# A change to a kernel

A Trainium2 kernel in raw Bass. Each change is traced through the code before it is run; then its result is given, and at the end why.

## The inputs

From the reference program:

~~~python
D_MODEL = 1024
BATCH = 1
SEQ = 512
DEPTH = 1
N_MEM = 256
D_MIX = D_MODEL
D_A = D_MIX // 4
D_B = D_MIX // 4
D_C = D_MIX // 2
H_A = 4
H_B = 4
H_C = 4
DH_A = D_A // H_A
DH_B = D_B // H_B
DH_C = D_C // H_C
CHUNK = 128
CONV_B = 31
CONV_C = 4
CONV_F = 3
N_XHEADS = 4
DH_X = D_MODEL // N_XHEADS
D_FF = ((8 * D_MODEL // 3 + 255) // 256) * 256
D_IN = 2 * D_A + 2 * D_B + 2 * D_C + 2 * H_C
RMS_EPS = 1e-6
LN_EPS = 1e-5
DEPTH_2 = 2
NSA_HEADS = 8
NSA_KV_GROUPS = 2
NSA_HPG = NSA_HEADS // NSA_KV_GROUPS
NSA_HEAD_DIM = 64
NSA_WIDTH = NSA_HEADS * NSA_HEAD_DIM
NSA_KV_WIDTH = NSA_KV_GROUPS * NSA_HEAD_DIM
NSA_N_KV = 6
CMP_BLOCK = 32
CMP_STRIDE = 16
SEL_BLOCK = 64
SEL_TOP_N = 16
WINDOW = 512
NSA_QBLOCK = 64
POOL_WINDOWS = (2, 4, 8, 16)
POOL_GROUPS = len(POOL_WINDOWS)
POOL_WIDTH = D_MODEL - NSA_WIDTH
POOL_GROUP_DIM = POOL_WIDTH // POOL_GROUPS
A_IN = NSA_WIDTH + NSA_N_KV * NSA_KV_WIDTH + 3 * NSA_HEADS + POOL_WIDTH
GLA_HEADS = 4
GLA_KEY_WIDTH = D_MODEL // 2
def setup_inputs(seed=0):
    out = dict(first_inputs(seed))
    for name, value in second_inputs(seed + 1).items():
        if name != "x":
            out[name + "_2"] = value
    return out
def setup_inputs(seed=0):
    import zlib
    import numpy as np
    out = dict(_drawn_inputs(seed))
    spreads = {}
    factors = {'b_igate': 64.0,
     'ln_a_g': 8.0,
     'ln_a_b': 8.0,
     'conv_b_b': 4.263,
     'gn_b_g': 8.0,
     'gn_b_b': 8.0,
     'conv_c_b': 3.972,
     'hn_c_g': 7.498,
     'skip_c': 8.0,
     'norm_x_g': 8.0,
     'norm_mem_g': 8.0,
     'norm_ffn_g': 4.052,
     'conv_f_b': 5.231,
     'a_cmp_pos_2': 7.066,
     'a_cmp_b1_2': 39.956,
     'c_gate_b_2': 5.258}
    for name, (base, spread) in spreads.items():
        noise = np.random.default_rng([zlib.crc32(name.encode()), seed]).standard_normal(out[name].shape)
        drawn = base * np.exp(spread * noise) if base else spread * noise
        out[name] = __import__('jax').numpy.asarray(drawn.astype(out[name].dtype))
    for name, factor in factors.items():
        out[name] = (out[name] * factor).astype(out[name].dtype)
    return out
~~~

## The kernel

This version passes the check below. Parts that the changes do not touch are left out, as marked.

~~~python
from contextlib import ExitStack
import numpy as np
import concourse.bass as bass
from concourse import mybir
F32 = mybir.dt.float32
F32R = mybir.dt.float32r
BF16 = mybir.dt.bfloat16
ACT = mybir.ActivationFunctionType
ALU = mybir.AluOpType
AX = mybir.AxisListType
P = 128
D = 1024
S = 512
# ... lines 14 to 32 left out
START, END = {}, {}
# ... lines 34 to 37 left out
N_TILES = _at
NORMS = ["mix", "mem", "xat", "ffn", "fin", "ln1a", "ln2a", "ln1b", "ln2b"]
LAYER_NORMS = NORMS[5:]
KEPT = ["ln1a", "ln2a", "ln1b"]
LATE = ["xat", "ffn", "fin"]
BEFORE_STAGE = {"mix": "mix_in", "xat": "xq", "ffn": "glu0", "fin": "nsa_in", "ln1a": "mlp_a", "ln2a": "gla_in",
# ... lines 44 to 80 left out
def weight_stream(i):
# ... lines 82 to 98 left out
    first = len(tiles)
# ... lines 100 to 103 left out
    memory = tiles[first:]
    for at, tile in zip(K_TILE + V_TILE, memory):
        tiles[first + at] = tile
# ... lines 107 to 220 left out
def memory_map(nc):
# ... lines 222 to 257 left out
    end = nc.sbuf_usable_end
# ... lines 259 to 264 left out
    assert e <= end, (e, end)
# ... lines 266 to 278 left out
    assert e <= end
# ... lines 280 to 286 left out
    assert e <= end, (e, end)
# ... lines 288 to 293 left out
    e = fill(arena, [("a_g", [S]), ("q_g", [4, S]), ("k_g", [4, S]), ("v_g", [TB, D]), ("gz", [S]), ("gt", [S]),
                     ("gb", [S]), ("decay", [4, 8]), ("ss_g", [TB]), ("rstd_g", [TB])])
    assert e <= end, (e, end)
    fill(y, [("att_g", [2, TB, P]), ("kd_tok", [2, TB, P]), ("kt_g", [4, S])])
# ... lines 298 to 307 left out
        self.misc = ctx.enter_context(nc.psum_tensor("misc", [P, 4, 512], F32))[:]
# ... lines 309 to 320 left out
    def sem(self, name):
        if name not in self.sems:
            self.sems[name] = self.ctx.enter_context(self.nc.semaphore(name))
        return self.sems[name]
# ... lines 325 to 332 left out
class Parts:
    def __init__(self, first, n, rest):
        self.first, self.n, self.rest = first, n, rest
    def __getitem__(self, at):
        rows, k = at
        return self.first[rows, k] if k < self.n else self.rest[rows, k]
class Own:
    def __init__(self, engine, sem, base=0):
        self.engine, self.sem, self.base, self.n = engine, sem, base, 0
# ... lines 342 to 350 left out
def blk(b, n=P):
    return slice(b * n, (b + 1) * n)
def bf(ap):
    return ap.bitcast(F32)
def tensor_program(pr, pe):
    nc, m, acc, misc, sem = pr.nc, pr.m, pr.acc, pr.misc, pr.sem
    mm, turn = nc.tensor.matmul, nc.tensor.transpose
# ... lines 358 to 378 left out
    def opening_of(t0, first_tile, hi, lo, high, ready, before, kc=KC, also=None, ready_before=None):
# ... lines 380 to 394 left out
    def pair_opening(t0, hi, lo, high, ready, before, alone, free, also=None):
# ... lines 396 to 419 left out
    def tokens(t0, width, hi, lo, blocks, ready=None, beside=None, banks=None):
        per = TILE // width
        tiles = KC // per
        for j in range(tiles):
            pe.wait_ge(sem("weights_split"), t0 + j + 1)
            w_hi, w_lo = (m[w][:, (t0 + j) % RING].rearrange("p k n -> p (k n)") for w in ("w_hi", "w_lo"))
            for b in range(blocks):
                per_bank = 512 // width
                first, final = b % per_bank == 0, b % per_bank == per_bank - 1
                if banks is None:
                    if j == 0 and first:
# ... lines 431 to 434 left out
                for i in range(per):
                    k = j * per + i
                    mm(out, hi[:, k, blk(b)], w_hi[:, blk(i, width)], start=k == 0 and first, stop=False)
# ... lines 438 to 447 left out
        before = chunks_before(norm)
# ... lines 449 to 474 left out
    def sum_features(name, part):
# ... lines 476 to 481 left out
        first = N_TILES if name == LAYER_NORMS[-1] else START[BEFORE_STAGE[name]]
        pe.wait_ge(sem("tile_out"), first)
        mm(misc[:, 0, :], ones, m["h"][:, KC - 1], start=False, stop=True).then_inc(sem("ln_mean"), 1)
        sum_squares(name)
        if first < N_TILES:
            idle_products(4, first % RING)
# ... lines 488 to 532 left out
        bank = pr.values_bank(j // 2)
# ... lines 534 to 612 left out
    for head in range(1, 4):
# ... lines 614 to 703 left out
    def glu_group(g, first=0):
        t0, n, before = START["glu%d" % g], GLU_GROUPS[g], sum(GLU_GROUPS[:g])
        for j in range(first, 2 * n):
# ... lines 707 to 716 left out
    def nsa_tile(j, after=None):
# ... lines 718 to 725 left out
    def compress(first):
        def after(k):
            for at in (first + 2 * k, first + 2 * k + 1):
# ... lines 729 to 797 left out
        bank = misc[:, 2 + tb % 2]
# ... lines 799 to 840 left out
    for g in (2, 3):
        pool_out(g)
    n_values(len(BATCHES) - 1)
    def nsa_opening():
        first = START["nsa_out"]
        slots = [(first + j) % RING for j in range(3)]
        for j in range(3):
            claim(first + j)
        for k in (4, 5, 6, 7, 0, 1, 2, 3):
            if k >= 4:
                pe.wait_ge(sem("pool_high"), k - 3)
            elif k == 0:
                pe.wait_ge(sem("n_y_high"), TB)
            for slot in slots:
                mm(acc[:, slot], m["w_hi"][:, slot, k], y_hi[:, k], start=k == 4, stop=False)
                mm(acc[:, slot], m["w_lo"][:, slot, k], y_hi[:, k], start=False, stop=False)
            if k >= 4:
                pe.wait_ge(sem("n_pool"), k - 3)
            elif k == 0:
                pe.wait_ge(sem("n_y"), TB)
            for slot in slots:
                last = mm(acc[:, slot], m["w_hi"][:, slot, k], y_lo[:, k], start=False, stop=k == 3)
                if k == 3:
                    last.then_inc(sem("tile_done"), 1)
    def normed_stage(name, norm):
        for c in range(3, KC):
            if c == HALF + 1:
                sum_features(norm, 0)
            dense(START[name] + c, (START[name] + c) % RING, y_hi, y_lo)
        sum_features(norm, 1)
    def mlp_group(name, g, norm, high, next_norm=None):
        t0 = g * 16 + START[name]
        opening(t0, START[name], norm)
        for j in range(3, 8):
            dense(t0 + j, (START[name] + j) % RING, x_hi, x_lo)
        opening_of(t0 + 8, START[name] + 8, y_hi, y_lo, high, "tile_out", g * 8, ready_before=t0)
        for c in range(3, KC):
            if next_norm and c == HALF + 1:
                sum_features(next_norm, 0)
            dense(t0 + 8 + c, (START[name] + 8 + c) % RING, y_hi, y_lo)
        if next_norm:
            sum_features(next_norm, 1)
    def mlp(name, norm, high, next_norm):
        with pe.Fori(0, GROUPS - 1) as g:
            mlp_group(name, g, norm, high)
        mlp_group(name, GROUPS - 1, norm, high, next_norm)
    nsa_opening()
    normed_stage("nsa_out", "ln1a")
    mlp("mlp_a", "ln1a", "mlp_a_high", "ln2a")
    stage("gla_in", x_hi, x_lo, 4, norm="ln2a")
    gate_w2 = pr.view("gate_w2").rearrange("p (h n) -> p h n", h=4)
    pe.wait_ge(sem("tile_out"), START["gla_in"] + 1)
    for head in range(4):
        mm(misc[:, head, :], gate_w2[0:16, head], m["a_g"][0:16], start=True, stop=True).then_inc(sem("gla_z"), 1)
        t = START["gla_in"] + 4 + head
        dense(t, t % RING, x_hi, x_lo)
    dense(START["gla_in"] + 8, START["gla_in"] % RING, x_hi, x_lo)
    def r_tile(c, beside=None):
        t = START["gla_in"] + 17 + c
        slot = t % RING
        out = acc[:, 1 - c % 2]
        pe.wait_ge(sem("weights_split"), t + 1)
        pe.wait_ge(sem("tile_out"), START["gla_in"] + (14, 17)[c] if c < 2 else t - 1)
        for k in range(KC):
            mm(out, m["w_hi"][:, slot, k], x_hi[:, k], start=k == 0, stop=False)
            mm(out, m["w_hi"][:, slot, k], x_lo[:, k], start=False, stop=False)
            last = mm(out, m["w_lo"][:, slot, k], x_hi[:, k], start=False, stop=k == KC - 1)
            if k == KC - 1:
                last.then_inc(sem("tile_done"), 1)
            if beside:
                beside(k)
    def gla_scores(head):
        pe.wait_ge(sem("gla_k"), 4)
        if head:
            pe.wait_ge(sem("gla_att"), 2 * head)
            pe.wait_ge(sem("gla_kd"), head)
        for n in range(8):
            last = mm(misc[blk(n % 2, 64), 0, blk(n // 2, 64)], m["kt_g"][:, head, blk(n, 64)],
                      m["q_g"][:, head, blk(n, 64)], start=True, stop=True)
        last.then_inc(sem("gla_scores"), 1)
# ... lines 921 to 938 stand in the diff
        return bank[:, blk(tb % 2, 256)]
    def gla_out(head):
        pe.wait_ge(sem("gla_att"), 2 * head + 2)
        if head == 3:
            pe.wait_ge(sem("gla_kd"), 4)
            pe.wait_ge(sem("gla_state"), 28)
        elif head:
            pe.wait_ge(sem("gla_scaled"), head)
        for tb in range(TB):
            mm(o_bank(head, tb), m["att_g"][:, head % 2, tb], m["v_g"][:, tb, blk(head, 256)], start=tb % 2 == 0, stop=False)
        for tb in range(TB):
            out = o_bank(head, tb)
            for n in (2 * tb, 2 * tb + 1):
                if n:
                    pe.wait_ge(sem("gla_state"), 7 * head + n)
                    last = mm(out[blk(n % 2, 64)], m["q_g"][:, head, blk(n, 64)], m["state"][:, head % 2, n - 1],
                              start=False, stop=tb % 2 == 1)
            last.then_inc(sem("gla_o"), 1)
    def gla_feature(head, e):
        pe.wait_ge(sem("gla_scaled"), head + 1)
        c = 2 * head + e
        if c in (0, 7):
            pe.wait_ge(sem("gla_att"), 8)
        else:
            pe.wait_ge(sem("gla_gained"), c)
        bank = misc[:, c // 7]
        for tb in range(TB):
            last = turn(bank[:, blk(tb)], m["y_tok"][:, tb, blk(e)], ident)
        last.then_inc(sem("gla_y_turned"), 1)
    def feature_beside(head, e, step):
        def beside(k):
            if k == step:
                gla_feature(head, e)
        return beside
# ... lines 973 to 993 stand in the diff
    r_tile(4)
    gla_out(3)
    r_tile(5)
    gla_feature(2, 0)
    r_tile(6, feature_beside(2, 1, 3))
    gla_feature(3, 0)
    r_tile(7, feature_beside(3, 1, 5))
    pe.wait_ge(sem("tile_out"), END["gla_in"] - 1)
    opening_of(START["gla_out"], START["gla_out"], y_hi, y_lo, "gla_high", "gla_y", 0)
    normed_stage("gla_out", "ln1b")
    mlp("mlp_b", "ln1b", "mlp_b_high", "ln2b")
def scalar_program(pr, act):
    nc, m, acc, misc, sem = pr.nc, pr.m, pr.acc, pr.misc, pr.sem
    f = nc.scalar.activation
    z = m["z"]
    own = Own(act, sem("act_step"))
    def out(t, slot, dst, func=ACT.Copy, src=None, **more):
        act.wait_ge(sem("tile_done"), t + 1)
        f(dst, acc[:, slot] if src is None else src, func, **more).then_inc(sem("tile_out"), 1)
    def out_wide(t, last, dst, func=ACT.Copy, src=None):
        act.wait_ge(sem("tile_done"), last + 1)
        f(dst, acc[:, t % RING] if src is None else src, func).then_inc(sem("tile_out"), 1)
    def rsqrt(dst, src, scale, eps, name):
        own.link(f(dst, src, ACT.Ln, bias=eps, scale=scale))
        f(dst, dst, ACT.Exp, scale=-0.5).then_inc(sem(name), 1)
    def square(name, k, src, n=S):
        if k >= 3:
            act.wait_ge(sem("norm_added"), chunks_before(name) + k - 1)
        dst = m["sq"][:, k % 2, 0:n] if k else pr.norm_banks(name, n)[0]
        f(dst, src[:, k], ACT.Square).then_inc(sem("norm_sq"), 1)
    def high_chunks(name, high, keep, chunks=range(KC + 1)):
        before = chunks_before(name)
        for k in chunks:
            if k < KC:
                act.wait_ge(sem("norm_scaled"), scaled_before(name) + k + 1)
                high(k)
            if k and keep:
                act.wait_ge(sem("norm_ready"), before + k)
                keep(k - 1)
    def logs():
        nc.scalar.preload_act_table_set("natural_log_exp_and_others")
    def rms_rstd(name, n=S):
        rstd, summed, _ = pr.norm_banks(name, n)
        act.wait_ge(sem("norm_summed"), NORMS.index(name) + 1)
        rsqrt(rstd, summed, 1.0 / D, RMS_EPS, "norm_rstd")
    def rms_high(name, hi, n=S, chunks=range(KC + 1)):
        banks = pr.norm_banks(name, n)[2]
        def high(k):
            f(hi[:, k], banks[k % 3], ACT.Copy).then_inc(sem("norm_high"), 1)
        high_chunks(name, high, None, chunks)
    def residual_rms(name, t0, gain):
        logs()
        for k in range(KC):
            act.wait_ge(sem("tile_out"), t0 + k + 1)
            if k >= 2:
                act.wait_ge(sem("norm_ready"), chunks_before(name) + k - 1)
            own.link(f(pr.late_bank(k), m["h"][:, k], ACT.Copy, scale=pr.col(gain, k)))
            f(m["x_hi"][:, k], pr.late_bank(k), ACT.Copy).then_inc(sem("norm_high"), 1)
            square(name, k, m["h"])
        act.wait_ge(sem("norm_summed"), NORMS.index(name) + 1)
        rsqrt(m["r_late"], pr.norm_banks(name)[1], 1.0 / D, RMS_EPS, "norm_rstd")
    def residual_ln(name, t0):
        logs()
        i = LAYER_NORMS.index(name)
        for k in range(HALF):
            act.wait_ge(sem("ln_centred"), HALF * i + k + 1)
            square(name, k, m["h"])
        for k in range(HALF, KC):
            act.wait_ge(sem("tile_out"), t0 + k + 1)
            square(name, k, m["h"])
        rstd, _, banks = pr.norm_banks(name)
        act.wait_ge(sem("ln_mean"), 2 * i + 2)
        act.wait_ge(sem("norm_added"), chunks_before(name) + KC - 1)
        f(m["sq"][:, 0], misc[:, 0, :], ACT.Square, scale=1.0 / D).then_inc(sem("ln_mean_sq"), 1)
        act.wait_ge(sem("ln_var"), i + 1)
        rsqrt(rstd, rstd, 1.0, LN_EPS, "norm_rstd")
        bias, at = name[:3] + "_b", KC * (name[3] == "b")
        alpha_b = m["alpha_b"][:, 16 * (name[2] == "2"):]
        def high(k):
            f(m["x_hi"][:, k], banks[k % 3], ACT.Identity, bias=pr.col(bias, at + k)).then_inc(sem("norm_high"), 1)
# ... lines 1074 to 1154 left out
        bank = acc[:, 3]
        f(bank, bank, ACT.Copy, scale=pr.col("hn_c_g", head)).then_inc(sem("cell_gained"), 1)
# ... lines 1157 to 1166 left out
    for head in range(1, 4):
# ... lines 1168 to 1230 left out
        t0, before = START["glu%d" % g], sum(GLU_GROUPS[:g])
# ... lines 1232 to 1352 left out
    def v_out(part):
        t = t0 + 9 + 4 * part
        for b in range(TB):
            if b < TB - 1:
                act.wait_ge(sem("gla_v"), (TB - 1) * part + b + 1)
                f(m["v_g"][:, b, blk(part, 512)], acc[:, (t + b) % RING], ACT.Copy).then_inc(sem("tile_out"), 1)
            else:
                out_wide(t + b, t + 3, m["v_g"][:, b, blk(part, 512)])
# ... lines 1361 to 1377 left out
    def gla_kd(head):
        act.wait_ge(sem("gla_turned"), head + 1)
        if head >= 2:
            act.wait_ge(sem("gla_update"), 7 * head - 7)
        f(m["kd_tok"][:, head % 2], misc[:, 3, :].rearrange("p (b n) -> p b n", b=TB), ACT.Copy).then_inc(sem("gla_kd"), 1)
    def o_bank(head, tb):
        bank = misc[:, 2 + tb // 2] if head == 3 else acc[:, 2 + tb // 2]
# ... lines 1385 to 1396 left out
    gla_kd(0)
    v_out(1)
    r_out(0)
    gla_kd(1)
    r_out(1)
    logs()
    gla_kd(2)
# ... lines 1404 to 1406 left out
    gla_kd(3)
# ... lines 1408 to 1414 left out
    def y_high(first, end):
        act.wait_ge(sem("gla_o"), 16)
        for c in range(first, end):
# ... lines 1418 to 1427 left out
def vector_program(pr, dve):
    nc, m, acc, misc, sem = pr.nc, pr.m, pr.acc, pr.misc, pr.sem
# ... lines 1430 to 1438 left out
        before = chunks_before(name)
# ... lines 1440 to 1448 left out
        before = chunks_before(name)
# ... lines 1450 to 1535 left out
    def take(t, slot, c, first=None):
        dve.wait_ge(sem("tile_out"), t)
        dve.wait_ge(sem("tile_done"), t + 1)
        if first is not None:
            own.link(v.tensor_tensor(first, acc[:, slot], h[:, c], ALU.add))
# ... lines 1541 to 1550 left out
    def stage_add(name):
        def add(k, first=None):
            t = START[name] + k
            take(t, t % RING, k, first)
# ... lines 1555 to 1580 left out
        before = own.n
# ... lines 1582 to 1607 left out
    for head in range(4):
# ... lines 1609 to 1611 left out
    before = own.n
# ... lines 1613 to 1642 left out
    before = own.n - TB
# ... lines 1644 to 1666 left out
        for sb, bank, at, counted in ((0, misc[:, 0], 0, 1), (1, misc[:, 1], 0, 2), (3, misc[:, 1], 3 * P, 2),
                                      (2, acc[:, 2], 0, 3)):
# ... lines 1669 to 1705 left out
        bank = acc[:, 3]
# ... lines 1707 to 1715 left out
    for head in range(1, 4):
# ... lines 1717 to 1778 left out
        t0, before = START["glu%d" % g], sum(GLU_GROUPS[:g])
# ... lines 1780 to 1928 left out
        for g in range(2):
            for i in range(heads):
                prob = m["p_n"][:, b % 3, g, i * n:(i + 1) * n]
                last = v.tensor_scalar(prob, prob, r[:, g, i:i + 1], None, ALU.mult)
            last.then_inc(sem("n_scaled"), 1)
    def n_low(tb):
        dve.wait_ge(sem("n_y_high"), tb + 1)
        v.tensor_tensor(m["y_lo"][:, 0:4, blk(tb)], misc[:, 2 + tb % 2].rearrange("p (j n) -> p j n", j=4),
                        bf(m["y_hi"][:, 0:4, blk(tb)]), ALU.subtract).then_inc(sem("n_y"), 1)
    pool_low(0)
    n_max(0)
    n_max(1)
    n_scale(0)
    dve.wait_ge(sem("cmp_turned"), 2)
    v.tensor_copy(m["pct"][:, 4:8], misc[:, 2, :].rearrange("p (j n) -> p j n", j=4)).then_inc(sem("cmp_pt"), 1)
    n_scale(1)
    pool_order = [(g, k) for g in (2, 3) for k in range(g + 4)]
    for b in range(len(BATCHES)):
        tb, br, c0, heads = BATCHES[b]
        n = heads * (tb + 1) * P
        if b == 0:
            n_max(2)
            pool_low(1)
        elif b < len(BATCHES) - 1:
            n_scale(b + 1)
        if b + 3 < len(BATCHES):
            n_max(b + 3)
        if b < len(pool_order):
            pool_step(*pool_order[b])
        if b and BATCHES[b - 1][0] < tb:
            n_low(tb - 1)
    for g in (2, 3):
        pool_low(g)
    n_low(TB - 1)
    residual_ln("ln1a", START["nsa_out"], stage_add("nsa_out"))
    def mlp(name, norm):
        def up(g):
            for j in range(8):
                t, slot = g * 16 + (START[name] + j), (START[name] + j) % RING
                dve.wait_ge(sem(name + "_relu"), g * 8 + (j + 1))
                v.tensor_tensor(acc[:, slot], acc[:, slot], z[:, slot], ALU.mult).then_inc(sem(name + "_product"), 1)
                dve.wait_ge(sem(name + "_high"), g * 8 + (j + 1))
                v.tensor_tensor(m["y_lo"][:, j], acc[:, slot], bf(m["y_hi"][:, j]), ALU.subtract)\
                    .then_inc(sem("tile_out"), 1)
        def down(g, c, first=None):
            take(g * 16 + (START[name] + 8 + c), (START[name] + 8 + c) % RING, c, first)
        with dve.Fori(0, GROUPS - 1) as g:
            up(g)
            for c in range(KC):
                down(g, c)
        up(GROUPS - 1)
        residual_ln(norm, START[name] + 16 * (GROUPS - 1) + 8, lambda c, first=None: down(GROUPS - 1, c, first))
    mlp("mlp_a", "ln2a")
    t0 = START["gla_in"]
    gz, gt, gb = m["gz"], m["gt"], m["gb"]
    own.mark(v.memset(m["att_g"], 0.0))
    per_chunk = gb.rearrange("p (n c) -> p n c", c=GLA_CHUNK)
    for head in range(4):
        dve.wait_ge(sem("gla_ln"), head + 1)
        own.link(v.scalar_tensor_tensor(gz, gz, 0.0, gt, ALU.min, ALU.subtract))
        v.tensor_tensor_scan(gb, pr.view("keep"), gz, 0.0, ALU.mult, ALU.add).then_inc(sem("gla_b"), 1)
        dve.wait_ge(sem("gla_exp"), 3 * head + 2)
        own.mark(v.tensor_tensor(m["kt_g"][:, head], m["k_g"][:, head], gt, ALU.mult))
        own.mark(v.scalar_tensor_tensor(m["q_g"][:, head], m["q_g"][:, head], float(P) ** -0.5, gz, ALU.mult, ALU.mult))
        own.settle()
        v.tensor_tensor(gz.rearrange("p (n c) -> p n c", c=GLA_CHUNK),
                        per_chunk[:, :, GLA_CHUNK - 1:].to_broadcast([P, 8, GLA_CHUNK]), per_chunk, ALU.subtract)\
            .then_inc(sem("gla_rest"), 1)
        dve.wait_ge(sem("gla_exp"), 3 * head + 3)
        v.tensor_tensor(m["k_g"][:, head], m["k_g"][:, head], gz, ALU.mult).then_inc(sem("gla_k"), 1)
    def gla_local(head):
        dve.wait_ge(sem("gla_scores"), head + 1)
        if head >= 2:
            dve.wait_ge(sem("gla_o"), 4 * head - 4)
        for odd in range(2):
            rows = blk(odd, 64)
            v.tensor_tensor(m["att_g"][rows, head % 2, :, blk(odd, 64)], misc[rows, 0, 0:256].rearrange("p (b n) -> p b n", b=TB),
                            pr.view("gla01")[rows].unsqueeze(1).to_broadcast([64, TB, GLA_CHUNK]), ALU.mult)\
                .then_inc(sem("gla_att"), 1)
    def gla_states(head, first, end):
# ... lines 2009 to 2016 stand in the diff
                dve.wait_ge(sem("gla_state"), i)
                v.scalar_tensor_tensor(state[:, n], state[:, n - 1], m["decay"][:, head, n:n + 1], update,
                                       ALU.mult, ALU.add).then_inc(sem("gla_state"), 1)
    def o_bank(head, tb):
        bank = misc[:, 2 + tb // 2] if head == 3 else acc[:, 2 + tb // 2]
        return bank[:, blk(tb % 2, 256)]
    def gla_scale(head):
        dve.wait_ge(sem("gla_rstd"), head + 1)
        if head:
            dve.wait_ge(sem("gla_y_turned"), 2 * head)
        for tb in range(TB):
            last = v.tensor_scalar(m["y_tok"][:, tb], o_bank(head, tb), m["rstd_g"][:, tb:tb + 1], None, ALU.mult)
            if tb < TB - 1:
                own.mark(last)
        last.then_inc(sem("gla_scaled"), 1)
    def gla_gain(c):
        dve.wait_ge(sem("gla_y_turned"), c + 1)
        dve.wait_ge(sem("tile_out"), t0 + 17 + c + 1)
        v.scalar_tensor_tensor(m["r_g"][c], misc[:, c // 7], pr.col("gla_g", c % 2), m["r_g"][c], ALU.mult, ALU.mult)\
            .then_inc(sem("gla_gained"), 1)
    gla_local(0)
    gla_states(0, 0, 7)
    gla_local(1)
    gla_states(1, 0, 7)
    gla_local(2)
    gla_states(2, 0, 2)
    gla_scale(0)
    gla_states(2, 2, 7)
    gla_local(3)
    gla_gain(0)
    gla_states(3, 0, 1)
    gla_gain(1)
    gla_states(3, 1, 2)
    gla_scale(1)
    gla_states(3, 2, 7)
    gla_gain(2)
    gla_gain(3)
    gla_scale(2)
    gla_gain(4)
    gla_gain(5)
    gla_scale(3)
    def y_low(first, end):
        for c in range(first, end):
            dve.wait_ge(sem("gla_high"), c + 1)
            v.tensor_tensor(m["y_lo"][:, c], m["r_g"][c], bf(m["y_hi"][:, c]), ALU.subtract).then_inc(sem("gla_y"), 1)
    y_low(0, 4)
    gla_gain(6)
    y_low(4, 6)
    gla_gain(7)
    y_low(6, KC)
    residual_ln("ln1b", START["gla_out"], stage_add("gla_out"))
    mlp("mlp_b", "ln2b")
def gpsimd_program(pr, pool):
    nc, m, sem = pr.nc, pr.m, pr.sem
    def split(slot, t, turn):
        pool.wait_ge(sem("weights_in%d" % slot), turn * 16)
        if not isinstance(t, int) or t >= RING:
            pool.wait_ge(sem("tile_done"), t - RING + 1)
        pool.sem_inc(sem("tile_claimed"), 1)
        hi = m["w_hi"][:, slot].rearrange("p k n -> p (k n)")
        nc.gpsimd.tensor_scalar(hi, m["raw"][:, slot], 1.0, 0.0, ALU.mult, ALU.add).then_inc(sem("weights_high"), 1)
        pool.wait_ge(sem("weights_high"), t + 1)
        nc.gpsimd.tensor_tensor(m["w_lo"][:, slot].rearrange("p k n -> p (k n)"), m["raw"][:, slot], bf(hi),
                                ALU.subtract).then_inc(sem("weights_split"), 1)
    for slot in range(RING):
        split(slot, slot, 1)
    with pool.Fori(1, N_TILES // RING) as r:
        for slot in range(RING):
            split(slot, r * RING + slot, r + 1)
    for slot in range(N_TILES % RING):
        split(slot, N_TILES // RING * RING + slot, N_TILES // RING + 1)
def sync_program(pr, sp):
    m, sem, dram = pr.m, pr.sem, pr.dram
    for half in range(2):
        k = blk(half, HALF)
        sp.dma_start(m["h"][:, k], dram["x"][:, k]).then_inc(sem("x_in%d" % half), 16)
    rounds = N_TILES // RING
    stream = dram["weights"][0:rounds * RING].rearrange("(r j) p n -> r j p n", j=RING)
    for slot in range(RING):
        sp.dma_start(m["raw"][:, slot], dram["weights"][slot]).then_inc(sem("weights_in%d" % slot), 16)
# ... lines 2097 to 2150 left out
~~~

## The check

Each version is built for the chip and then run in the instruction-level simulator with its race detector on. The run must end, and the outputs must be finite and agree with the reference within bounds. A version can fail by a data race, a semaphore race, a deadlock, NaN or inf, wrong values, a read of memory that it has not written, or a refusal by the build. The simulator fills memory that was never written with NaN and refuses most reads of bytes that still belong to an earlier tile.

## Change 1, to the kernel above

~~~diff
--- before.py
+++ after.py
@@ -921,18 +921,17 @@
         for tb in range(TB):
             last = turn(misc[:, 3, blk(tb)], m["k_g"][:, head, blk(tb)], ident)
         last.then_inc(sem("gla_turned"), 1)
-    def gla_updates(head):
+    def gla_updates(head, first, end):
+        pe.wait_ge(sem("gla_kd"), head + 1)
+        if head or first:
+            pe.wait_ge(sem("gla_state"), 7 * head + first)
+        for n in range(first, end):
+            mm(misc[:, 1 + n % 2, blk(n % 4 // 2, 256)], m["kd_tok"][blk(n % 2, 64), head % 2, n // 2],
+               m["v_g"][blk(n % 2, 64), n // 2, blk(head, 256)], start=True, stop=True).then_inc(sem("gla_update"), 1)
+    def first_updates(head):
         def beside(k):
-            if k % 2 == 0:
-                return
-            if k == 1:
-                pe.wait_ge(sem("gla_kd"), head + 1)
-            for n in range(k - 1, min(k + 1, 7)):
-                i = 7 * head + n
-                if i >= 2:
-                    pe.wait_ge(sem("gla_state"), i - 1)
-                mm(misc[:, 1 + i % 2, 0:256], m["kd_tok"][blk(n % 2, 64), head % 2, n // 2],
-                   m["v_g"][blk(n % 2, 64), n // 2, blk(head, 256)], start=True, stop=True).then_inc(sem("gla_update"), 1)
+            if k == 2:
+                gla_updates(head, 0, 4)
         return beside
     def o_bank(head, tb):
         bank = misc[:, 2 + tb // 2] if head == 3 else acc[:, 2 + tb // 2]
@@ -973,21 +972,24 @@
     tokens(START["gla_in"] + 9, 512, x_hi, x_lo, TB, "gla_v")
     gla_scores(0)
     tokens(START["gla_in"] + 13, 512, x_hi, x_lo, TB, "gla_v")
-    r_tile(0, gla_updates(0))
+    r_tile(0, first_updates(0))
+    gla_updates(0, 4, 7)
     gla_scores(1)
-    r_tile(1, gla_updates(1))
+    r_tile(1, first_updates(1))
+    gla_updates(1, 4, 7)
     gla_out(0)
     gla_scores(2)
-    r_tile(2, gla_updates(2))
+    r_tile(2, first_updates(2))
+    gla_updates(2, 4, 7)
     gla_scores(3)
     gla_out(1)
     gla_feature(0, 0)
-    last_updates = gla_updates(3)
     def updates_and_feature(k):
         if k == 2:
+            gla_updates(3, 0, 4)
             gla_feature(0, 1)
-        last_updates(k)
     r_tile(3, updates_and_feature)
+    gla_updates(3, 4, 7)
     gla_feature(1, 0)
     gla_out(2)
     gla_feature(1, 1)
@@ -2009,8 +2011,8 @@
         state = m["state"][:, head % 2]
         for n in range(first, end):
             i = 7 * head + n
-            dve.wait_ge(sem("gla_update"), i + 1)
-            update = misc[:, 1 + i % 2, 0:256]
+            dve.wait_ge(sem("gla_update"), 7 * head + (4 if n < 4 else 7))
+            update = misc[:, 1 + n % 2, blk(n % 4 // 2, 256)]
             if n == 0:
                 v.tensor_copy(state[:, 0], update).then_inc(sem("gla_state"), 1)
             else:
~~~

### Trace

1. The diff, hunk by hunk.
- Hunk 1, TensorE: `gla_updates` becomes a batch over `n` in `first..end-1`, with the waits `gla_kd >= head+1` and `gla_state >= 7*head+first`. The output moves from `misc[:, 1 + i % 2, 0:256]` to `misc[:, 1 + n % 2, blk(n % 4 // 2, 256)]`. `first_updates` issues batch 0..3 at `k == 2`.
- Hunk 2, TensorE order: batch 4..6 follows each `r_tile(0..3)`. Head 3's batch 0..3 comes just before `gla_feature(0, 1)`.
- Hunk 3, VectorE `gla_states`: the wait becomes `gla_update >= 7*head + (4 or 7)`, and `update` takes the new address.

2. Addresses. n=0: bank 1, columns 0:256. n=1: bank 2, 0:256. n=2: bank 1, 256:512. n=3: bank 2, 256:512. n=4: bank 1, 0:256. n=5: bank 2, 0:256. n=6: `6 % 4 // 2 = 1`, bank 1, 256:512. Writer and reader use the same expression. Each output is [128, 256] fp32 inside one 512-column bank, and the SBUF operands are unchanged. Counts stay at 7 increments a head, 28 in all, matching `gla_state >= 28` in `gla_out(3)`.

3. Do two row tiles meet in one bank? The operands start at partition `64 * (n % 2)`. The Trainium skill, "PSUM — Partial Sum Buffer", states that writes from different row tiles must not reach one bank at once. Even n (rows 0:64) always goes to bank 1 and odd n (rows 64:128) always to bank 2, so each bank has one row tile within a batch.

4. Does `start=True` for n=2 spoil n=0 in bank 1? The same page states that the first-matmul flag clears the written-bits of the bank, not its data. Every update is a single matmul with `start=True, stop=True`, and VectorE reads the data afterwards. No accumulation group is open in `misc` 1 or 2 then; `r_tile` accumulates in `acc[:, 1 - c % 2]`.

5. VectorE read against TensorE write. Head 0, n=0..3 wait for `gla_update >= 4`: all four matmuls are complete, each increment riding on its matmul. Batch 4..6 waits `gla_state >= 4`, the increments carried by the reads of n=0..3. VectorE n=4..6 wait `>= 7`. Head 1's first batch waits `gla_state >= 7`. Head 3: TensorE waits 21 and 25, VectorE waits 25 and 28. The two engines alternate on banks 1 and 2 and never overlap. Each semaphore has one incrementing engine. For head 0, batch 0..3 has no `gla_state` wait, as `head or first` is 0.

6. Who used the new columns 256:512 before head 0? `mm(misc[:, head, :], gate_w2..., ...)` writes banks 1 and 2 whole. The ScalarE lines that read them are left out. `gla_scores(0)` precedes on TensorE and waits `gla_k >= 4`. That comes after VectorE's `gla_ln >= 4` and `gla_exp >= 12` waits. The gate values for all heads were thus consumed before the first update is issued. Each updated region is written by its matmul before its read.

7. Other users of banks 1 and 2 during the updates. `gla_feature` uses `misc[:, c // 7]`: bank 0 for c below 7, bank 1 for c=7. The turn into bank 1 is issued inside `r_tile(7)`, after `gla_out(3)` waited `gla_state >= 28`. `o_bank(3, tb)` uses banks 2 and 3 whole, behind `gla_kd >= 4` and `gla_state >= 28`. `gla_scores` uses bank 0 and the key turns bank 3. All later uses of banks 1 and 2 stand behind the count 28.

8. `kd_tok` reuse. ScalarE `gla_kd(head)` for head 2 waits `gla_update >= 7`, for head 3 `>= 14`: all updates of head-2 are complete. Those counts still mean the same matmuls. TensorE reaches count 7 before `gla_scores(1)` and 14 before `gla_out(0)`, with no dependence on `gla_kd` 3 or 4. The read of `v_g` part 1 by heads 2 and 3 follows `v_out(1)` through ScalarE's later `gla_kd` increments and the `tile_out` waits of `r_tile`.

9. `state` slot reuse, since VectorE waits changed. `gla_states(2, 0, ..)` writes `state[:, 0]`, which `gla_out(0)` read. It follows `gla_local(2)`, which waits `gla_o >= 4`, and the count 18 of `gla_update` is raised after `gla_out(0)` on TensorE. For head 3, `gla_local(3)` waits `gla_o >= 8`. The new waits are never lower than `i + 1`: 4 covers n=0..3 and 7 covers n=4..6. No order is lost.

10. Deadlock, heads 0 and 1. Batch (0,0..3) needs `gla_kd >= 1`; ScalarE issues `gla_kd(0)` before `v_out(1)`. VectorE runs `gla_local(0)`, needing `gla_scores >= 1`, then n=0..3, raising `gla_state` to 4. TensorE finishes `r_tile(0)`, passes the wait at 4 and raises `gla_update` to 7. `gla_scores(1)` needs `gla_att >= 2` and `gla_kd >= 1`, both met. ScalarE `r_out(0)` then `gla_kd(1)` depend on `r_tile(0)` and the turn for head 1. Head 1 repeats with 7, 11 and 14.

11. Deadlock, head 2. Batch (2,0..3) needs `gla_state >= 14` and `gla_kd >= 3`. VectorE does `gla_states(2, 0, 2)` at `gla_update >= 18`, then `gla_scale(0)` waits `gla_rstd >= 1`, then n=2,3 bring `gla_state` to 18. TensorE holds at `gla_state >= 18` before `gla_scores(3)`. Does `gla_rstd >= 1` arrive? The ScalarE lines 1404 to 1406 are left out. They stand after `gla_kd(2)` and before `gla_kd(3)`. The old code waited `gla_state >= 17` for n=4 (`i - 1`, i=18), also past `gla_scale(0)`, and did so inside `r_tile(2)`. The new wait at 18 comes later in TensorE's stream, after `tile_done` of `r_tile(2)`, so it asks nothing more of ScalarE.

12. Deadlock, head 3. At `k == 2` of `r_tile(3)`, batch (3,0..3) needs `gla_kd >= 4` and `gla_state >= 21`. The old code waited `gla_kd >= 4` earlier, at `k == 1`. `gla_states(2, 2, 7)` gives 21 from `gla_update >= 21`, already raised. `gla_feature(0, 1)` needs `gla_gained >= 1` from `gla_gain(0)`, which stands before `gla_states(3, 0, 1)` and needs the turn of `gla_feature(0, 0)` and `tile_out` for r tile 0. VectorE then does n=0 at 25, `gla_gain(1)` (turn count 2, issued), n=1, and `gla_scale(1)` (`gla_rstd >= 2`, `gla_y_turned >= 2`). Then n=2,3 give 25. The producer of `gla_rstd` 2 is left out. The old code needed `gla_state >= 24` inside `r_tile(3)`, which also lies past `gla_scale(1)`, so that increment depends on nothing after `r_tile(3)`. Batch (3,4..6) runs, VectorE reaches 28, and `gla_gain(2)` is served by `gla_feature(1, 0)` next.

13. Weighing. No race, cycle, wrong address or illegal operand was found. The riskiest new access is batch 4..6 overwriting bank 1 and bank 2 columns that VectorE has just read; `pe.wait_ge(sem("gla_state"), 7 * head + first)` closes it. The remaining doubt lies in the unprinted ScalarE order around `gla_rstd`, which steps 11 and 12 bound. The version should pass.

Verdict before the run: it passes the check (chance of passing: 90 in 100).

### Result

The version passed the check.

## Why change 1 passed

A near version failed with a data race:

~~~text
PsumBankConflict: PSUM bank conflict (core 0): DVE READ(misc) and the earlier PE WRITE(misc) both use PSUM bank 5, partitions 0-31, and nothing orders them: the earlier instruction is PE instruction #6363 and engine DVE is only synchronized with PE instructions through #6361.
Prior Instruction I-10970 :  PE Matmult out=[dt.float32@misc_set+768:[[2048, 128], [1, 256]]] in=[dt.float32@v_g_133_set+1024:[[4096, 64], [1, 256]], dt.float32@kd_tok_141_set+128:[[1024, 64], [1, 128]]] start_tensor_calc=True stop_tensor_calc=True tile_size=(64, 128) tile_position=(0, 0)  update:S[gla_update]++1
[cut]
~~~

From that version to this one:

~~~diff
--- before.py
+++ after.py
@@ -924,13 +924,12 @@
     def gla_updates(head, first, end):
         pe.wait_ge(sem("gla_kd"), head + 1)
+        if head or first:
+            pe.wait_ge(sem("gla_state"), 7 * head + first)
         for n in range(first, end):
-            i = 7 * head + n
-            if i >= 4:
-                pe.wait_ge(sem("gla_state"), i - 3)
-            mm(misc[:, 1 + i % 2, blk(i % 4 // 2, 256)], m["kd_tok"][blk(n % 2, 64), head % 2, n // 2],
+            mm(misc[:, 1 + n % 2, blk(n % 4 // 2, 256)], m["kd_tok"][blk(n % 2, 64), head % 2, n // 2],
                m["v_g"][blk(n % 2, 64), n // 2, blk(head, 256)], start=True, stop=True).then_inc(sem("gla_update"), 1)
     def first_updates(head):
         def beside(k):
-            if k == 3:
+            if k == 2:
                 gla_updates(head, 0, 4)
         return beside
@@ -987,5 +986,5 @@
     gla_feature(0, 0)
     def updates_and_feature(k):
-        if k == 3:
+        if k == 2:
             gla_updates(3, 0, 4)
             gla_feature(0, 1)
@@ -2013,6 +2012,6 @@
         for n in range(first, end):
             i = 7 * head + n
-            dve.wait_ge(sem("gla_update"), i + 1)
-            update = misc[:, 1 + i % 2, blk(i % 4 // 2, 256)]
+            dve.wait_ge(sem("gla_update"), 7 * head + (4 if n < 4 else 7))
+            update = misc[:, 1 + n % 2, blk(n % 4 // 2, 256)]
             if n == 0:
                 v.tensor_copy(state[:, 0], update).then_inc(sem("gla_state"), 1)
~~~

The risk is that two updates now stand in one bank at the same time: n=0 and n=2 both land in `misc[:, 1]`, at columns 0:256 and 256:512. The Trainium skill, "PSUM — Partial Sum Buffer", states that two engines collide per bank and quadrant even on disjoint columns, and the message enforces this rule.

`dve.wait_ge(sem("gla_update"), 7 * head + (4 if n < 4 else 7))` holds every read until its whole batch is complete. `pe.wait_ge(sem("gla_state"), 7 * head + first)` holds the next batch until all earlier reads are done.

The near version waited `gla_update >= i + 1`. In its message `misc_set+768` is 512 + 256, so `misc[:, 1, 256:512]`. `v_g` +1024, `kd_tok` +128 and tile position (0, 0) identify head 0, n=2. The read's own line is cut from the message. In `gla_states` the one read of that bank released before count 3 is the `tensor_copy` of n=0, at count 1, and the numbers fit it: synchronized through #6361, with the write at #6363.

The kernel before the change has the same `i + 1` wait. There, `gla_state >= i - 1` held write i until read i-2 of that bank was done. The near version's `i - 3` guards only the address: n=4 could write bank 1 while n=2 is read (not run). The pass comes from the simulator and settles nothing about the chip.

The trace in hindsight. Step 5 decided it: reads wait for 4 and 7 (25 and 28 for head 3), writes wait for 4 (21 and 25), so the engines alternate on both banks. Step 13 named TensorE's `gla_state` wait as the closing line, while the near version failed first on VectorE's `gla_update` wait, which step 5 had covered without citing the bank rule.

Steps 4, 6, 10, 11 and 12 rested partly on left-out lines: earlier users of banks 1 and 2, the body of `r_out` and the producer of `gla_rstd`. The result settles those doubts for the simulator: no race and no deadlock.

To carry over. When a change packs several matmul outputs into one PSUM bank and quadrant, check that each reader is ordered behind every write to that bank and quadrant that can be in flight, and that the next write is ordered behind every read of that bank and quadrant. A wait per address does not cover the other columns.
